# A change to a kernel

A Trainium2 kernel in raw Bass. Each change is traced through the code before it is run; then its result is given, and at the end why.

## The inputs

From the reference program:

~~~python
D_MODEL = 1024
BATCH = 1
SEQ = 256
DEPTH = 2
GRID_W = 64
CTX_LEN = 256
EPS = 1e-6
A_WIDTH = 512
A_GROUPS = 4
A_GROUP_DIM = A_WIDTH // A_GROUPS
A_CHUNK = 128
B_HEADS = 8
B_Q_LORA = 384
B_KV_LORA = 256
B_NOPE = 64
B_ROPE = 32
B_VDIM = 64
B_BLOCK = 128
ROPE_BASE = 10000.0
ROPE_FREQS = B_ROPE // 4
MLA_SCALE = (B_NOPE + B_ROPE) ** -0.5
C_HEADS = 8
C_HEAD = 64
C_WIDTH = C_HEADS * C_HEAD
C_DECAY_LORA = 64
C_AAA_LORA = 64
C_GATE_LORA = 128
C_N_DIR = 2
C_GN_EPS = 64e-5
DECAY_SCALE = 0.6065306597126334
B_COLS = B_Q_LORA + B_KV_LORA + B_ROPE
C_COLS = 3 * C_WIDTH + C_N_DIR * C_DECAY_LORA + C_N_DIR * C_AAA_LORA + C_GATE_LORA
A_COLS = 2 * A_WIDTH
G_COLS = 3 * D_MODEL
IN_COLS = B_COLS + C_COLS + A_COLS + G_COLS
Q_SL = slice(0, B_Q_LORA)
KV_SL = slice(B_Q_LORA, B_Q_LORA + B_KV_LORA)
KR_SL = slice(B_Q_LORA + B_KV_LORA, B_COLS)
C_SL = slice(B_COLS, B_COLS + C_COLS)
A_SL = slice(B_COLS + C_COLS, B_COLS + C_COLS + A_COLS)
N_EXPERTS = 16
TOP_K = 2
~~~

The reference program's inputs, by name, type and shape:

~~~text
x: float32 [1, 256, 1024]
c: float32 [1, 1024]
ctx: float32 [1, 256, 1024]
c_ctx: float32 [1024]
mod_w: float32 [2, 1024, 6144]
mod_b: float32 [2, 6144]
norm1_g: float32 [2, 1024]
norm2_g: float32 [2, 1024]
w_in: float32 [2, 1024, 6688]
a_v_gain: float32 [2, 512]
a_ws: float32 [2, 4, 128, 128]
a_bs: float32 [2, 4, 128]
b_q_norm: float32 [2, 384]
b_w_uq: float32 [2, 384, 768]
b_kv_norm: float32 [2, 256]
b_w_ukv: float32 [2, 256, 1024]
c_mu: float32 [2, 1920]
c_w0: float32 [2, 2, 512]
c_w2: float32 [2, 2, 64, 512]
c_a0: float32 [2, 2, 512]
c_a2: float32 [2, 2, 64, 512]
c_g2: float32 [2, 128, 512]
c_k_k: float32 [2, 512]
c_k_a: float32 [2, 512]
c_r_k: float32 [2, 8, 64]
c_gn_g: float32 [2, 512]
c_gn_b: float32 [2, 512]
w_up_a: float32 [2, 512, 1024]
w_up_b: float32 [2, 512, 1024]
w_up_c: float32 [2, 512, 1024]
w_o: float32 [2, 1024, 1024]
router_w: float32 [1024, 16]
router_b: float32 [16]
moe_w1: float32 [2, 16, 1024, 512]
moe_w3: float32 [2, 16, 1024, 512]
moe_w2: float32 [2, 16, 512, 1024]
final_g: float32 [1024]
~~~

## The kernel

This version passes the check below. Parts that the changes do not touch are left out, as marked.

~~~python
from contextlib import ExitStack
import numpy as np
import concourse.bass as bass
from concourse import mybir
F32 = mybir.dt.float32
ACT = mybir.ActivationFunctionType
ALU = mybir.AluOpType
AX = mybir.AxisListType
P = 128
DEPTH = 2
D = 1024
KT = D // P
# ... lines 13 to 25 left out
CW = 512
CH = 64
STEPS = TOK // CH
HS = 4
HU = 2
NE, NG, EPG, DE = 16, 4, 4, 512
# ... lines 32 to 37 stand in the diff
ZR, ZK, ZV, ZKK, ZW, ZA, ZG = 0, 4, 8, 12, 16, 17, 18
(C_ID, C_ONE, C_BONE, C_NDT, C_MS, C_MI, C_ND, C_NO, C_S00, C_S01, C_S10, C_S11, C_TRI, C_IOTA) = range(14)
NCONST = 14
def constants():
    c = np.zeros((NCONST, P, P), np.float32)
    row = np.arange(P)
    d, t = row // CH, row % CH
    same = d[:, None] == d[None, :]
    fwd = d[:, None] == 0
    before = np.where(fwd, t[:, None] < t[None, :], t[:, None] > t[None, :]) & same
    equal = np.eye(P, dtype=bool)
# ... lines 49 to 51 left out
    c[C_TRI] = row[:, None] < row[None, :]
    c[C_IOTA] = row[None, :]
# ... lines 54 to 56 left out
    c[C_NDT] = -(before & block).astype(np.float32)
    c[C_ND] = c[C_NDT].T
    c[C_NO] = -(before & ~block).astype(np.float32).T
# ... lines 60 to 63 left out
    return np.ascontiguousarray(c.transpose(1, 0, 2))
def small_constants():
    s = np.zeros((P, 2 + P + 16 + 4), np.float32)
# ... lines 67 to 70 left out
    s[:16, 2 + P:2 + P + 16] = np.eye(16)
    s[:, 2 + P + 16:] = [4.0, 3.0, 2.0, 1.0]
    return s
def rope_tables():
    nf = ROPE // 4
    tok = np.arange(LAT)
    pos = np.stack([tok // 64, tok % 64], 0).astype(np.float32)
    inv = np.power(np.float32(10000.0), -np.arange(nf, dtype=np.float32) / nf)
    out = np.zeros((P, 2, LAT), np.float32)
    for ax in range(2):
        ang = pos[ax][None, :] * inv[:, None]
        for half in range(2):
            r = ax * 2 * nf + half * nf
            out[64 + r:64 + r + nf, 0] = np.cos(ang)
            out[96 + r:96 + r + nf, 1] = np.sin(ang) * (-1.0 if half == 0 else 1.0)
    return out
SHARED = {
    "products_of_inverse": "p_nt2 p_n2 p_nt3 p_n4 p_nt4 p_x4 p_n8 p_x8 p_h p_ht p_x p_ht2 p_ht3 p_tt",
    "products_of_chain": "p_r p_u p_s p_o turned gram tokens_turned logits cums",
    "products_of_attention": "q_made k_made v_made scores prob_turned attended zb_summed",
    "products_of_rest": "norm_summed kk_summed read yc_turned mixed routed mod_turned row_turned placed",
# ... lines 92 to 104 stand in the diff
}
SEMAPHORE = {n: g for g, names in SHARED.items() for n in names.split()}
class Signals:
    def __init__(self, ctx, nc, known):
        self.ctx, self.nc, self.known = ctx, nc, known
        self.sems, self.count, self.at = {}, {}, {}
    def sem(self, name):
        name = SEMAPHORE.get(name, name)
        if name not in self.sems:
            self.sems[name] = self.ctx.enter_context(self.nc.semaphore(name))
            self.count[name] = 0
        return self.sems[name]
    def out(self, name, *key, by=1):
        s = self.sem(name)
        shared = SEMAPHORE.get(name, name)
        self.count[shared] += by
        self.at[(name, *key)] = self.count[shared]
        return s, by
    def skip(self, name, n):
        self.sem(name)
        self.count[name] += n
    def got(self, name, *key):
        value = self.known[(name, *key)] if self.known is not None else 1
        return self.sem(name), value
# ... lines 129 to 136 stand in the diff
        yield ("zb", l, i), w["zb"][l, i], SLOT
    for i in range(4):
        yield ("uq", l, i), w["uq"][l, i], 768
    yield ("uk", l, 0), w["uk"][l], SLOT
    yield ("uv", l, 0), w["uv"][l], SLOT
    for i in range(4):
        yield ("zu", l, i), w["zu"][l, i], SLOT
    for i in range(4):
        yield ("zv", l, i), w["zv"][l, i], SLOT
    for j in range(KT):
        for g in range(3):
            yield ("gate", l, j, g), w["gate"][l, g * KT + j], SLOT
        yield ("up", l, j, 0), w["up"][l, j, :, 0:1024], SLOT
        yield ("up", l, j, 1), w["up"][l, j, :, 1024:1536], 512
    for j in range(KT):
        yield ("wo", l, j), w["wo"][l, j], SLOT
def build(nc, w, out, known):
    with ExitStack() as ctx:
        def sb(name, shape):
            return ctx.enter_context(nc.sbuf_tensor(name, shape, F32))
        sg = Signals(ctx, nc, known)
        OUT, GOT = sg.out, sg.got
        x = sb("x", [P, KT, TOK])
        h = sb("h", [P, KT, TOK])
        y = sb("y", [P, 12, TOK])
        ring = sb("ring", [P, RING, SLOT])
        con = sb("con", [P, NCONST, P])
        small = sb("small", [P, 150])
        vec = sb("vec", [P, NVEC])
        rep = sb("rep", [P, 4, CW])
        lora = sb("lora", [P, 3, CW])
        misc = sb("misc", [P, 2, CW])
        bias2 = misc[0:2, :, :]
        cs = misc[:, 0, :].rearrange("p (a t) -> p a t", a=2)
        bs = sb("bs", [P, 4, P])
        ws = sb("ws", [P, 4, P])
        rw = sb("rw", [P, KT, NE])
        rb = sb("rb", [P, NE])
# ... lines 175 to 180 stand in the diff
        st = sb("st", [P, 64])
        rt = sb("rt", [P, 512])
        arena = sb("arena", [P, 24640])
        passes = ctx.enter_context(nc.sbuf_tensor("passes", [P, 1], mybir.dt.int32))
        ps = ctx.enter_context(nc.psum_tensor("ps", [P, 8, 512], F32))
        def C(i):
            return con[:, i, :]
        def view(at, *dims):
            n = int(np.prod(dims))
            a = arena[:, at:at + n]
            if len(dims) == 2:
                return a.rearrange("p (a b) -> p a b", b=dims[1])
            if len(dims) == 3:
                return a.rearrange("p (a b c) -> p a b c", b=dims[1], c=dims[2])
            return a
        sq = view(0, 8, 512)
        zc = view(0, 19, 512)
        osb = view(9728, STEPS, 520)
        state = view(13888, HEADS, HD)
        MB = 14400
        class Unit:
            def __init__(self, s):
                def mat(i, n=1):
                    return view(MB + (20 * s + i) * HU * P, n * HU, P)
                self.m = [mat(i) for i in range(4)]
                self.mb, self.mg, self.ma, self.mr = self.m
                self.ar = view(MB + (20 * s + 4) * HU * P, HU, 2 * P)
# ... lines 208 to 221 left out
        raw = view(MB, 2, 2, 258)
        shs = view(MB + 1100, 2, 2, 256)
        kks = view(MB + 2200, 2, 512)
        zq = view(0, 5, 512)
        qt = view(2560, HEADS, 512)
        kt_ = view(6656, HEADS, 512)
        vt = view(10752, 4, 512)
        pr = view(12800, 2, 2, 512)
        prt = view(14848, 2, 1024)
        rtmp = view(16896, 2, 2, 256)
        rsq = view(17920, 2, 512)
        ut = view(0, 4, 512)
        vg = view(2048, 4, 512)
        at = view(4096, 4, 512)
# ... lines 236 to 242 stand in the diff
        htok = y[:, 0:8, :].rearrange("p (n a) t -> p n (a t)", a=2)
        xg = [hb[:, u * 1024:(u + 1) * 1024] for u in range(2)]
        pk = [hb[:, 2048 + u * 512:2560 + u * 512].rearrange("p (n s) -> p n s", s=CAP) for u in range(2)]
        back = [hb[:, 3072 + u * 512:3584 + u * 512] for u in range(2)]
        het = [y[:, 8 + u, :] for u in range(2)]
# ... lines 248 to 255 left out
        x_final = {}
        loads = [q for l in range(DEPTH) for q in stream(l, w)]
        slot_of = {key: i % RING for i, (key, _, _) in enumerate(loads)}
        def t0_of(l):
            return CTX if l == DEPTH - 1 else 0
# ... lines 261 to 263 left out
        def keep0(l, c):
            return l < DEPTH - 1 or c >= STEPS // 2
# ... lines 266 to 271 left out
        def attention_pairs(l):
            return [(s, hh) for s in (range(2) if l < DEPTH - 1 else range(1, 2)) for hh in range(HEADS)]
        block = ctx.enter_context(nc.Block())
        @block.sync
        def _(sp):
            sp.dma_start(x[:, :, :], w["x"]).then_inc(*OUT("x_in", by=16))
            for dst, name in ((con[:, :, :], "con"), (small[:, :], "small"), (cs[64:P, :, :], "cs"), (rw[:, :, :], "rw"),
# ... lines 279 to 292 stand in the diff
                        for dst, name in ((vec[:, :], "vec"), (rep[:, :, :], "rep"), (lora[:, :, :], "lora"),
                                          (bias2[:, :, :], "bias2"), (bs[:, :, :], "bs"), (ws[:, :, :], "ws")):
                            sp.dma_start(dst, w[name][l]).then_inc(*OUT("param_in", l, by=16))
                sp.wait_ge(*GOT(f"x_added{l}", KT - 1))
                sp.wait_ge(*GOT("norm_summed", l, 1))
                sp.wait_ge(*GOT("passes_set", l))
                passes_sp = sp.value_load(passes[0:1, 0:1], min_val=1, max_val=TOK // CAP)
                x_final[l, "sp"] = passes_sp * (NE * KT) + KT
                pairs13 = w["w13"][l].rearrange("(i u) p k n -> i u p k n", u=2)
                pairs2 = w["w2"][l].rearrange("(i u) p k n -> i u p k n", u=2)
                with sp.Fori(0, passes_sp, 1) as p:
                    sp.wait_ge(sg.sem(f"x_added{l}"), p * (NE * KT) + KT)
                    for u in range(2):
                        sp.dma_start(w13[:, u, :, :], pairs13[0, u]).then_inc(sg.sem(f"w13_in{u}{l}"), 16)
                        sp.dma_start(w2[:, u, :, :], pairs2[0, u]).then_inc(sg.sem(f"w2_in{u}{l}"), 16)
                    with sp.Fori(0, NE // 2 - 1, 1) as i:
                        for u in range(2):
                            sp.wait_ge(sg.sem(f"y_done{l}"), p * NE + i * 2 + (u + 1))
                            sp.dma_start(w13[:, u, :, :], pairs13[1:][i, u]).then_inc(sg.sem(f"w13_in{u}{l}"), 16)
                            sp.dma_start(w2[:, u, :, :], pairs2[1:][i, u]).then_inc(sg.sem(f"w2_in{u}{l}"), 16)
            sp.wait_ge(*GOT("out_ready",))
            sp.dma_start(out, h[:, :, 0:LAT]).then_inc(*OUT("out_stored", by=16))
            sp.wait_ge(*GOT("out_stored"))
        @block.tensor
        def _(pe):
            def weights(*key):
                pe.wait_ge(*GOT(f"slot{slot_of[key]}", *key))
                return ring[:, slot_of[key], :]
            def norm(l, which):
                t0 = 0 if l < DEPTH and which == 0 else CTX if l == DEPTH else t0_of(l)
                if which == 1:
                    pe.wait_ge(*GOT(f"x_added{l}", KT - 1))
                for k in range(KT):
                    pe.wait_ge(*GOT("squared", l, which, k))
                    mm = pe.matmul(ps[:, 7, t0:], C(C_ONE), sq[:, k, t0:], start=(k == 0), stop=(k == KT - 1))
                mm.then_inc(*OUT("norm_summed", l, which))
            def full(dst, wt, rhs, n, t0):
                for k in range(n):
                    mm = pe.matmul(dst, wt[:, k * P:(k + 1) * P], rhs[:, k, t0:TOK], start=(k == 0), stop=(k == n - 1))
                return mm
# ... lines 333 to 339 stand in the diff
                        wt = weights("mod", l, 4 * n + q)
                        for i in range(2):
                            k = 2 * q + i
# ... lines 343 to 349 stand in the diff
                mm.then_inc(*OUT("mod_turned", l))
            def rwkv_inputs(l):
                pe.wait_ge(*GOT("param_in", l))
                pe.wait_ge(*GOT("h_done", l, 0))
                pe.wait_ge(*GOT("mod_ready", l))
                for i in range(15):
                    wt = weights("zc", l, i)
                    if i >= 2:
                        pe.wait_ge(*GOT("raw_copied", l, i - 2))
                    full(ps[:, i % 2, :], wt, h, KT, 0).then_inc(*OUT("chunk_used", "zc", l, i))
                for f in range(4):
                    pe.wait_ge(*GOT("kk_squared", l, f))
                    if f >= 2:
                        pe.wait_ge(*GOT("kk_rooted", l, f - 2))
# ... lines 364 to 403 left out
            def rwkv_unit(l, c, s, u):
# ... lines 405 to 470 left out
                if c == 0:
                    pe.wait_ge(*GOT("state_clear", l))
# ... lines 473 to 502 left out
            def rwkv_readout(l):
                pe.wait_ge(*GOT("zg_done", l))
# ... lines 505 to 577 left out
            def attention(l):
# ... lines 579 to 595 left out
                for n, (s, hh) in enumerate(pairs):
# ... lines 597 to 608 left out
                    if n >= 2:
                        pe.wait_ge(*GOT("yb_kept", l, n - 2))
# ... lines 611 to 614 left out
            def gmlp(l):
                t0 = t0_of(l)
                pe.wait_ge(*GOT("yb_kept", l, len(attention_pairs(l)) - 1))
                pe.wait_ge(*GOT("yb_kept", l, len(attention_pairs(l)) - 2))
# ... lines 619 to 637 left out
            def merge(l):
# ... lines 639 to 641 left out
                for j in range(KT):
                    for g in range(3):
# ... lines 644 to 646 left out
                        full(ps[:, g, t0:TOK], wt, h, KT, t0).then_inc(*OUT("chunk_used", "gate", l, j, g))
                    for g in range(3):
# ... lines 649 to 656 left out
                        if g:
                            mm.then_inc(*OUT("chunk_used", "up", l, j, g // 2))
                pe.wait_ge(*GOT("merged", l, KT - 1, 4))
                for j in range(KT):
                    wt = weights("wo", l, j)
                    if j >= 2:
                        pe.wait_ge(*GOT(f"x_added{l}", j - 2))
                    full(ps[:, 6 + j % 2, t0:TOK], wt, mg, KT, t0).then_inc(*OUT("chunk_used", "wo", l, j))
            def router(l):
                t0 = t0_of(l)
                pe.wait_ge(*GOT("h_done", l, 1))
# ... lines 668 to 688 left out
            def experts(l):
                t0 = t0_of(l)
                tiles = range(t0 // P, NT)
                def S(name):
                    return sg.sem(f"{name}{l}")
# ... lines 694 to 696 left out
                with pe.Fori(0, n_passes, 1) as p:
                    with pe.Fori(0, NE // 2, 1) as j:
# ... lines 699 to 724 left out
                        for u in range(2):
# ... lines 726 to 733 left out
                            if u == 0:
                                pe.wait_ge(S("x_added"), n * KT + KT)
# ... lines 736 to 740 left out
                        for u in range(2):
                            pe.wait_ge(S("ye_kept"), n + (u + 1))
                            pe.wait_ge(S("back_kept"), n + (u + 1))
                            for d in range(KT):
                                if u or d >= 2:
                                    pe.wait_ge(S("x_added"), n * KT + (KT + KT * u + d - 1))
# ... lines 747 to 753 stand in the diff
                rwkv_readout(l)
                attention_inputs(l)
                attention(l)
                gmlp(l)
                merge(l)
# ... lines 759 to 761 left out
            norm(DEPTH, 0)
        @block.scalar
        def _(act):
            def A_(o, i, f, **kw):
                return act.activation(o, i, f, **kw)
            def norm(l, which):
                t0 = 0 if l < DEPTH and which == 0 else CTX if l == DEPTH else t0_of(l)
                for k in range(KT):
                    if which == 1:
                        act.wait_ge(*GOT(f"x_added{l}", k))
                        if k == 0:
                            act.wait_ge(*GOT("chunk_used", "wo", l, KT - 1))
                    elif l:
                        act.wait_ge(sg.sem(f"x_added{l - 1}"), x_final[l - 1, "act"])
                    else:
                        act.wait_ge(*GOT("x_in"))
                    A_(sq[:, k, t0:], x[:, k, t0:], ACT.Square).then_inc(*OUT("squared", l, which, k))
                act.wait_ge(*GOT("norm_summed", l, which))
                act.wait_ge(*GOT("eps_set"))
                A_(rt[:, t0:], ps[:, 7, t0:], ACT.Sqrt, bias=eps[:, 0:1], scale=1.0 / D).then_inc(*OUT("norm_rooted", l, which))
                if l == DEPTH:
                    return
                for k in range(KT):
                    act.wait_ge(*GOT("x_scaled", l, which, k))
                    for s in range(t0 // CTX, 2):
                        v = h[:, k, s * CTX:(s + 1) * CTX]
                        ins = A_(v, v, ACT.Identity, scale=gain[:, which, k, s:s + 1],
                                bias=mod[:, 24 * which + k, s:s + 1])
                        ins.then_inc(*(OUT("h_done", l, which) if k == KT - 1 and s == 1 else OUT("h_part", l, which, k, s)))
            def copy(o, i):
                return A_(o, i, ACT.Copy)
            def rwkv_inputs(l):
                for i in range(15):
                    act.wait_ge(*GOT("chunk_used", "zc", l, i))
                    if i == 0:
                        act.wait_ge(*GOT("raw_clear", l))
                    if i >= 2:
                        act.wait_ge(*GOT("z_mixed", l, i - 2))
                    copy(raw[:, i % 2, :, 1:257], ps[:, i % 2, :].rearrange("p (s t) -> p s t", s=2)) \
                        .then_inc(*OUT("raw_copied", l, i))
                for f in range(4):
                    act.wait_ge(*GOT("kk_clamped", l, f))
                    A_(kks[:, f % 2, :], kks[:, f % 2, :], ACT.Sqrt).then_inc(*OUT("kk_rooted", l, f))
# ... lines 805 to 809 left out
            def rwkv_step(l, c, s):
# ... lines 811 to 813 left out
                if c == 0:
                    act.wait_ge(*GOT("lora_clear", l))
                    act.wait_ge(*GOT("z_mixed", l, 13))
# ... lines 817 to 827 left out
                for q in range(2):
                    A_(t.tok[q], ps[:, C_, q * 256:(q + 1) * 256], ACT.Tanh, scale=0.5).then_inc(*OUT("tanhed", *k, q))
# ... lines 830 to 835 left out
                A_(t.tok[4], ps[:, D_, 0:256], ACT.Exp, scale=DECAY).then_inc(*OUT("exps", *k, 0))
                A_(t.tok[3], ps[:, D_, 256:512], ACT.Exp, scale=-DECAY).then_inc(*OUT("exps", *k, 1))
                A_(t.tok[2], ps[:, D_, 0:256], ACT.Exp, scale=-DECAY).then_inc(*OUT("exps", *k, 2))
                A_(t.end, ps[:, C_, 0:HS], ACT.Exp, scale=-DECAY).then_inc(*OUT("exps", *k, 3))
                yield
            def rwkv_unit(l, c, s, u):
# ... lines 842 to 845 left out
                def keep(name, src, bank, dst):
                    act.wait_ge(*GOT(src, *k))
                    copy(dst, ps[:, bank, 0:HU * P].rearrange("p (h t) -> p h t", t=P)).then_inc(*OUT(name, *k))
# ... lines 849 to 888 left out
            def rwkv_readout(l):
                A_(zc[:, ZG, :], zc[:, ZG, :], ACT.Sigmoid).then_inc(*OUT("zg_done", l))
                for i in range(t0_of(l) // P, NT):
                    act.wait_ge(*GOT("var_done", l, i))
                    A_(st[:, 16:24], st[:, 16:24], ACT.Sqrt, bias=eps[:, 1:2], scale=1.0 / HD).then_inc(*OUT("var_rooted", l, i))
# ... lines 894 to 896 left out
            def attention_inputs(l):
# ... lines 898 to 901 left out
                for i in range(5):
# ... lines 903 to 905 left out
                    A_(rsq[:, i % 2, :], zq[:, i, :], ACT.Square).then_inc(*OUT("zb_squared", l, i))
                for i, (bank, n) in enumerate(((2, QL), (3, KVL))):
                    act.wait_ge(*GOT("zb_summed", l, 2 if i == 0 else 4))
                    A_(pr[:, 0, i, :], ps[:, bank, :], ACT.Sqrt, bias=eps[:, 0:1], scale=1.0 / n).then_inc(*OUT("zb_rooted", l, i))
# ... lines 910 to 918 left out
            def attention(l):
                pairs = attention_pairs(l)
                def probabilities(n):
# ... lines 922 to 928 left out
                    for q in range(2):
                        A_(pr[:, n % 2, q, 0:nk * P], ps[:, n % 2 * 2 + q, 0:nk * P], ACT.Exp, scale=MLA_SCALE,
                          bias=st[:, 32 + n % 2 * 8 + q:33 + n % 2 * 8 + q],
                          accum_out=st[:, 34 + n % 2 * 8 + q:35 + n % 2 * 8 + q]).then_inc(*OUT("prob", l, n, q))
                def keep(n):
# ... lines 934 to 942 left out
                    copy(y[r, 4 + hh // 2, s * CTX:(s + 1) * CTX], ps[r, 6 + n % 2, 0:256]).then_inc(*OUT("yb_kept", l, n))
# ... lines 944 to 948 left out
            def gmlp(l):
                t0 = t0_of(l)
                for i in range(4):
                    act.wait_ge(*GOT("chunk_used", "zu", l, i))
                    A_(ut[:, i, t0:], ps[:, 4 + i % 2, t0:], ACT.Gelu_apprx_tanh).then_inc(*OUT("u_gelu", l, i))
                act.wait_ge(*GOT("chunk_used", "zv", l, 3))
                for t in range(t0 // P, NT):
                    A_(vg[:, t, :], ps[:, t, :], ACT.Gelu_apprx_tanh).then_inc(*OUT("v_gelu", l, t))
                for t in range(t0 // P, NT):
                    act.wait_ge(*GOT("v_gelu", l, t))
                    if t > t0 // P:
                        act.wait_ge(*GOT("v_sq", l, t - 1))
                    A_(vsq, vg[:, t, :], ACT.Square, accum_out=st[:, 48 + t:49 + t]).then_inc(*OUT("v_sq", l, t))
                act.wait_ge(*GOT("v_sq", l, NT - 1))
                A_(st[:, 52 + t0 // P:56], st[:, 48 + t0 // P:52], ACT.Sqrt, bias=eps[:, 0:1], scale=1.0 / CW) \
# ... lines 964 to 969 stand in the diff
                        if j >= 2:
                            act.wait_ge(*GOT("merged", l, j - 2, 4))
                        elif j == 0 and g == 0:
                            act.wait_ge(*GOT("ya_done", l, 3))
                        A_(sgm[:, j % 2, g, t0:], ps[:, g, t0:], ACT.Sigmoid).then_inc(*OUT("gated", l, j, g))
            def experts(l):
                t0 = t0_of(l)
                def S(name):
                    return sg.sem(f"{name}{l}")
                act.wait_ge(*GOT("routed", l))
                A_(score[:, t0 // P:, :], ps[:, 6, t0 // P * NE:NT * NE].rearrange("p (t e) -> p t e", e=NE), ACT.Sigmoid) \
# ... lines 981 to 987 left out
                x_final[l, "act"] = n_passes * (NE * KT) + KT
                with act.Fori(0, n_passes, 1) as p:
                    with act.Fori(0, NE // 2, 1) as j:
# ... lines 991 to 996 left out
                        for u in range(2):
                            act.wait_ge(S("h13_done"), n + (u + 1))
                            A_(sil[u], ps[:, 3, :], ACT.Silu).then_inc(S("silu_done"), 1)
                        for u in range(2):
                            act.wait_ge(S("he_turned"), n + (u + 1))
                            copy(het[u], ps[:, 2, :]).then_inc(S("het_kept"), 1)
                            act.wait_ge(S("y_done"), n + (u + 1))
# ... lines 1004 to 1018 stand in the diff
                rwkv_readout(l)
                attention_inputs(l)
                attention(l)
                gmlp(l)
                merge(l)
                norm(l, 1)
                experts(l)
            norm(DEPTH, 0)
        @block.vector
        def _(dve):
# ... lines 1029 to 1032 left out
            def norm(l, which):
                t0 = 0 if l < DEPTH and which == 0 else CTX if l == DEPTH else t0_of(l)
                V.wait_ge(*GOT("norm_rooted", l, which))
                V.reciprocal(rt[:, t0:], rt[:, t0:]).then_inc(*OUT("norm_rs", l, which))
                V.wait_ge(*GOT("norm_rs", l, which))
                for k in range(KT):
                    if l == DEPTH:
                        V.scalar_tensor_tensor(out=h[:, k, 0:LAT], in0=x[:, k, CTX:], scalar=vec[:, V_FG + k:V_FG + k + 1],
# ... lines 1041 to 1058 stand in the diff
            def rwkv_inputs(l):
                V.wait_ge(*GOT("x_scaled", l, 0, KT - 1))
                V.memset(view(MB, 1032), 0.0).then_inc(*OUT("raw_clear", l))
                V.memset(rt[:, :], 0.0).then_inc(*OUT("lora_clear", l))
                V.memset(state, 0.0).then_inc(*OUT("state_clear", l))
                V.wait_ge(*GOT("mod_ready", l))
                where = list(range(12)) + [ZW, ZA, ZG]
                for i in range(15):
                    V.wait_ge(*GOT("raw_copied", l, i))
                    if i >= 2:
                        V.wait_ge(*GOT("z_mixed", l, i - 2))
                    r, s_ = raw[:, i % 2, :, :], shs[:, i % 2, :, :]
                    TT(s_, r[:, :, 0:256], r[:, :, 2:258], ALU.add).then_inc(*OUT("z_sides", l, i))
                    V.wait_ge(*GOT("z_sides", l, i))
                    V.tensor_scalar(s_, s_, mu2[:, 0, i:i + 1], None, ALU.mult).then_inc(*OUT("z_half", l, i))
                    V.wait_ge(*GOT("z_half", l, i))
                    V.scalar_tensor_tensor(out=zc[:, where[i], :].rearrange("p (s t) -> p s t", s=2), in0=r[:, :, 1:257],
                                           scalar=mu2[:, 1, i:i + 1], in1=s_, op0=ALU.mult, op1=ALU.add) \
                        .then_inc(*OUT("z_mixed", l, i))
                V.wait_ge(*GOT("z_mixed", l, 14))
                for f in range(4):
                    V.tensor_scalar(zc[:, ZKK + f, :], zc[:, ZK + f, :], vec[:, V_KK + f:V_KK + f + 1], None, ALU.mult) \
                        .then_inc(*OUT("kk_raw", l, f))
                for f in range(4):
                    V.wait_ge(*GOT("kk_raw", l, f))
                    if f >= 2:
                        V.wait_ge(*GOT("kk_done", l, f - 2))
                    TT(kks[:, f % 2, :], zc[:, ZKK + f, :], zc[:, ZKK + f, :], ALU.mult).then_inc(*OUT("kk_squared", l, f))
# ... lines 1087 to 1089 left out
                    V.wait_ge(*GOT("kk_rooted", l, f))
                    V.reciprocal(kks[:, f % 2, :], kks[:, f % 2, :]).then_inc(*OUT("kk_inv", l, f))
                    V.wait_ge(*GOT("kk_inv", l, f))
                    TT(zc[:, ZKK + f, :], zc[:, ZKK + f, :], kks[:, f % 2, :], ALU.mult).then_inc(*OUT("kk_done", l, f))
                V.wait_ge(*GOT("kk_done", l, 3))
                for s in range(2):
                    V.memset(view(MB + 20 * s * HU * P, 4 * HU * P), 0.0).then_inc(*OUT("blocks_clear", l))
# ... lines 1097 to 1101 left out
            def rwkv_step(l, c, s):
                k = (l, c, s)
                t = units[s]
                T = t.tok
# ... lines 1106 to 1112 left out
                V.tensor_copy(T[5], v).then_inc(*OUT("v_kept", *k))
                V.wait_ge(*GOT("tanhed", *k, 1))
                both = y[:, 0:2, own]
                V.tensor_scalar(both, both, 0.5, 0.5, ALU.mult, ALU.add).then_inc(*OUT("sig_done", *k))
                yield
                V.wait_ge(*GOT("sig_done", *k))
                TT(T[6], kk, T[1], ALU.mult).then_inc(*OUT("kka", *k))
# ... lines 1120 to 1125 left out
                TT(T[1], r, T[7], ALU.mult).then_inc(*OUT("bonus_a", *k))
                V.wait_ge(*GOT("bonus_a", *k))
                V.wait_ge(*GOT("exps", *k, 0))
                TT(T[6], T[6], T[4], ALU.mult).then_inc(*OUT("operand", *k, 0))
                TT(T[7], T[7], T[4], ALU.mult).then_inc(*OUT("operand", *k, 1))
                V.wait_ge(*GOT("exps", *k, 2))
                TT(T[3], kk, T[3], ALU.mult).then_inc(*OUT("operand", *k, 2))
                TT(T[2], r, T[2], ALU.mult).then_inc(*OUT("operand", *k, 3))
                TT(T[1], T[1], rep[:, 1, own], ALU.mult).then_inc(*OUT("bonus_b", *k))
# ... lines 1135 to 1138 left out
            def rwkv_unit(l, c, s, u):
# ... lines 1140 to 1156 left out
                TT(t.q, ps[:, C_:C_ + 2, :].rearrange("p b (h t) -> p (b h) t", t=2 * P)[:, :, P:],
                   C(C_MI).unsqueeze(1).to_broadcast([P, 2 * HU, P]), ALU.mult).then_inc(*OUT("masked", *k, 2))
# ... lines 1159 to 1164 left out
                TT(t.ma, bank(C_), t.x1, ALU.add).then_inc(*OUT("x2_done", *k))
# ... lines 1166 to 1168 left out
                TT(t.mr, bank(C_), t.ma, ALU.add).then_inc(*OUT("x4_done", *k))
# ... lines 1170 to 1172 left out
                TT(t.xt, bank(B), t.mr, ALU.add).then_inc(*OUT("xt_done", *k))
# ... lines 1174 to 1180 left out
                TT(t.nt4, bank(C_), t.nt4, ALU.add).then_inc(*OUT("w_done", *k))
# ... lines 1182 to 1187 left out
                TT(s_, ps[:, C_, 0:HU * HD].rearrange("p (h v) -> p h v", v=HD), s_, ALU.add).then_inc(*OUT("state_sum", *k))
# ... lines 1189 to 1193 left out
            def rwkv_readout(l):
                for i in range(t0_of(l) // P, NT):
                    def spread(a):
                        return a.unsqueeze(2).to_broadcast([P, HEADS, HD])
# ... lines 1198 to 1201 left out
                    V.tensor_reduce(st[:, 8:16], heads(ps[:, 0, :]), AX.X, ALU.add).then_inc(*OUT("ro", l, i, 0))
# ... lines 1203 to 1205 left out
                    TT(b, heads(ps[:, 2, :]), spread(st[:, 24:32]), ALU.mult).then_inc(*OUT("ro", l, i, 3))
                    V.wait_ge(*GOT("ro", l, i, 2))
                    TT(a, heads(ps[:, 0, :]), spread(st[:, 8:16]), ALU.subtract).then_inc(*OUT("ro", l, i, 4))
# ... lines 1209 to 1211 left out
                    V.tensor_reduce(st[:, 16:24], heads(tok[:, 2, :]), AX.X, ALU.add).then_inc(*OUT("var_done", l, i))
# ... lines 1213 to 1215 left out
                    TT(a, a, spread(st[:, 16:24]), ALU.mult).then_inc(*OUT("ro", l, i, 7))
# ... lines 1217 to 1221 left out
            def attention_inputs(l):
# ... lines 1223 to 1231 left out
                def rope(src, dst, name, *key):
                    b = rtmp[64:96, :, :, :]
                    TT(b[:, 0, 0, :], src[96:128, CTX:], cs[96:128, 1, :], ALU.mult).then_inc(*OUT("rope_sin", name, *key))
                    TT(b[:, 1, 0, :], src[64:96, CTX:], cs[64:96, 0, :], ALU.mult).then_inc(*OUT("rope_cos", name, *key))
                    V.wait_ge(*GOT("rope_cos", name, *key))
# ... lines 1237 to 1242 left out
                V.tensor_copy(kt_[64:96, 1:HEADS, :], kt_[64:96, 0:1, :].to_broadcast([32, HEADS - 1, TOK])) \
# ... lines 1244 to 1250 left out
            def attention(l):
                pairs = attention_pairs(l)
# ... lines 1253 to 1274 left out
            def gmlp(l):
# ... lines 1276 to 1283 left out
                for g in range(4):
                    V.wait_ge(*GOT("mixed", l, g))
                    o = at[:, g, t0:].rearrange("p (t i) -> p t i", i=P)
                    n = NT - t0 // P
                    V.scalar_tensor_tensor(out=o, in0=ps[:, 4 + g, t0:].rearrange("p (t i) -> p t i", i=P),
                                           scalar=vec[:, V_AVG + g:V_AVG + g + 1],
                                           in1=bs[:, g:g + 1, :].to_broadcast([P, n, P]), op0=ALU.mult, op1=ALU.add) \
                        .then_inc(*OUT("mix_biased", l, g))
                    V.wait_ge(*GOT("mix_biased", l, g))
# ... lines 1293 to 1299 stand in the diff
                    for g in range(3):
                        s_ = sgm[:, j % 2, g, t0:]
                        TT(s_ if g else o, ps[:, 3 + g, t0:], s_, ALU.mult).then_inc(*OUT("merged", l, j, g))
                    for g in (1, 2):
                        V.wait_ge(*GOT("merged", l, j, g + 1))
                        TT(o, o, sgm[:, j % 2, g, t0:], ALU.add).then_inc(*OUT("merged", l, j, 2 + g))
                for j in range(KT):
                    V.wait_ge(*GOT("chunk_used", "wo", l, j))
                    for s in range(t0 // CTX, 2):
                        r = slice(s * CTX, (s + 1) * CTX)
                        ins = V.scalar_tensor_tensor(out=x[:, j, r], in0=ps[:, 6 + j % 2, r], scalar=mod[:, 16 + j, s:s + 1],
                                                     in1=x[:, j, r], op0=ALU.mult, op1=ALU.add)
                    ins.then_inc(*OUT(f"x_added{l}", j))
            def router(l):
# ... lines 1314 to 1319 left out
                dec = rank.unsqueeze(1).to_broadcast([P, G, EPG])
# ... lines 1321 to 1326 left out
                def over(i, e=EPG):
                    return m[:, i, 0:G].unsqueeze(2).to_broadcast([P, G, e])
# ... lines 1329 to 1335 left out
                run(TT(sel[:, a:, :], score[:, a:, :], rb[:, :].unsqueeze(1).to_broadcast([P, n, NE]), ALU.add))
                top(grp(sel), 0, grp(first))
                run(V.scalar_tensor_tensor(out=grp(pick), in0=grp(first), scalar=-1e30, in1=grp(sel), op0=ALU.mult, op1=ALU.add))
                top(grp(pick), 1, grp(second))
                run(TT(m[:, 2, 0:G], m[:, 0, 0:G], m[:, 1, 0:G], ALU.add))
                def rows(i):
                    return m[:, i, 0:G].rearrange("p (t g) -> p t g", g=NG)
                dg = rank.unsqueeze(1).to_broadcast([P, n, NG])
                def wide(i):
                    return m[:, i, 0:n].unsqueeze(2).to_broadcast([P, n, NG])
# ... lines 1346 to 1350 left out
                run(TT(grp(first), grp(first), grp(second), ALU.add))
# ... lines 1352 to 1368 left out
            def experts(l):
# ... lines 1370 to 1372 left out
                def S(name):
                    return sg.sem(f"{name}{l}")
# ... lines 1375 to 1379 left out
                with V.Fori(0, n_passes, 1) as p:
                    V.wait_ge(S("x_added"), p * (NE * KT) + KT)
                    V.tensor_scalar(slots, slots, float(CAP), None, ALU.add).then_inc(S("slots_moved"), 1)
                    V.wait_ge(S("slots_moved"), p + 1)
                    with V.Fori(0, NE // 2, 1) as j:
# ... lines 1385 to 1397 left out
                        for u in range(2):
                            for d in range(KT):
                                V.wait_ge(S("scattered"), n * KT + (KT * u + d + 1))
                                V.wait_ge(S("x_added"), n * KT + (KT * u + d + 1))
# ... lines 1402 to 1406 left out
                                ins.then_inc(S("x_added"), 1)
# ... lines 1408 to 1425 left out
        def _(pool):
# ... lines 1427 to 1430 left out
            def run(ins, *key):
                ins.then_inc(*OUT(*key))
# ... lines 1433 to 1453 left out
            def rwkv_unit(l, c, s, u):
# ... lines 1455 to 1475 left out
                run(pool.tensor_tensor(t.x1, t.x1, t.b, ALU.add), "x1b_done", *k)
# ... lines 1477 to 1482 left out
                run(pool.tensor_tensor(t.nt4, t.nt, eye, ALU.add), "w1_done", *k)
# ... lines 1484 to 1486 left out
                run(pool.tensor_tensor(t.nt4, t.nt4, t.n4, ALU.add), "w2_done", *k)
# ... lines 1488 to 1492 left out
            for l in range(DEPTH):
                in_turn(lambda s: rwkv_flow(l, s))
        return sg.at
def layout(i):
    def chunk(wt):
        k, n = wt.shape[-2:]
        a = np.moveaxis(wt.reshape(wt.shape[:-2] + (k // P, P, n)), -3, -2)
        return a.reshape(a.shape[:-2] + (k // P * n,))
    def chunks(wt):
        L_, k, n = wt.shape
        a = wt.reshape(L_, k // P, P, n // P, P).transpose(0, 3, 2, 1, 4)
        return a.reshape(L_, n // P, P, k)
    def cols(v):
        return v.reshape(-1, P).T
    def per(f):
        return np.stack([f(l) for l in range(DEPTH)])
    swap = np.array([a * 16 + (1 - b) * 8 + f for a in range(2) for b in range(2) for f in range(8)])
# ... lines 1510 to 1513 left out
    zb = np.concatenate([w_in[:, :, :QL + KVL], kr, kr, kr, kr[:, :, swap]], -1)
    a0 = b_cols + c_cols
    uq = i["b_w_uq"].reshape(DEPTH, QL, HEADS, QK)
    uq = np.concatenate([uq, uq[..., NOPE + swap]], -1).reshape(DEPTH, 3, P, 4, 2, P).transpose(0, 3, 2, 4, 1, 5)
    ukv = i["b_w_ukv"].reshape(DEPTH, 2, P, HEADS, NOPE + VD)
    up = np.stack([i["w_up_a"], i["w_up_b"], i["w_up_c"]], 1).reshape(DEPTH, 3, 4, P, KT, P)
    zv = w_in[:, :, a0 + CW:a0 + 2 * CW].reshape(DEPTH, 4, 2, P, CW).transpose(0, 1, 3, 2, 4)
    ones = np.ones((1, P, 1), np.float32)
    def spread(v):
        return np.broadcast_to(v, (P,) + v.shape)
    xs = np.concatenate([i["ctx"][0], i["x"][0]], 0)
    d = {
        "x": xs.T.reshape(KT, P, TOK).transpose(1, 0, 2),
        "cc": np.stack([i["c_ctx"], i["c"][0]], -1).reshape(KT, P, 2).transpose(1, 0, 2),
# ... lines 1528 to 1534 stand in the diff
        "uk": ukv[..., :NOPE].transpose(0, 2, 3, 1, 4).reshape(DEPTH, P, SLOT),
        "uv": ukv[..., NOPE:].transpose(0, 2, 1, 3, 4).reshape(DEPTH, P, SLOT),
        "zu": chunks(w_in[:, :, a0:a0 + CW]),
        "zv": zv.reshape(DEPTH, 4, P, SLOT),
        "gate": chunks(w_in[:, :, a0 + 2 * CW:]),
        "up": up.transpose(0, 4, 3, 1, 2, 5).reshape(DEPTH, KT, P, 1536),
        "wo": chunks(i["w_o"]),
        "w13": np.concatenate([i["moe_w1"], i["moe_w3"]], -1).reshape(DEPTH, NE, KT, P, 2 * DE).transpose(0, 1, 3, 2, 4),
        "w2": i["moe_w2"].reshape(DEPTH, NE, 4, P, D).transpose(0, 1, 3, 2, 4),
        "vec": per(lambda l: np.concatenate([cols(i[n][l]) for n in ("norm1_g", "norm2_g", "mod_b", "b_q_norm", "b_kv_norm",
                                             "a_v_gain", "c_mu", "c_k_k")] + [cols(i["final_g"])], 1)),
        "rep": per(lambda l: spread(np.stack([i["c_k_a"][l], i["c_r_k"][l].reshape(-1), i["c_gn_g"][l], i["c_gn_b"][l]]))),
        "lora": per(lambda l: np.stack([i["c_w2"][l].reshape(P, CW), i["c_a2"][l].reshape(P, CW), i["c_g2"][l]], 1)),
        "bias2": per(lambda l: np.stack([i["c_w0"][l], i["c_a0"][l]], 1)),
        "bs": per(lambda l: spread(i["a_bs"][l])),
        "ws": i["a_ws"].transpose(0, 3, 1, 2),
    }
    return {k: np.ascontiguousarray(v) for k, v in d.items()}
def kernel(**inputs):
    import concourse.bacc as bacc
    from concourse.bass_utils import run_bass_kernel_spmd as run
    arrays = layout({k: np.asarray(v) for k, v in inputs.items()})
    known = None
    for _ in range(2):
# ... lines 1559 to 1563 left out
    return r.results[0]["out"].transpose(2, 1, 0).reshape(1, LAT, D)
~~~

## The check

Each version is built for the chip and then run in the instruction-level simulator with its race detector on. The run must end, and the outputs must be finite and agree with the reference within bounds. A version can fail by a data race, a semaphore race, a deadlock, NaN or inf, wrong values, a read of memory that it has not written, or a refusal by the build. The simulator fills memory that was never written with NaN and refuses most reads of bytes that still belong to an earlier tile.

## Change 1, to the kernel above

~~~diff
--- before.py
+++ after.py
@@ -32,6 +32,7 @@
 RING = 4
 SLOT = 1024
 CAP = P
+MOD_ROWS = 16 + 16 + 48
 FAR = 4096.0
 V_N1, V_N2, V_MODB, V_QN, V_KVN, V_AVG, V_MU, V_KK, V_FG = 0, 8, 16, 64, 67, 69, 73, 88, 92
 NVEC = 100
@@ -92,13 +93,13 @@
     "inverse_kept_by_act": "n2_kept n4_kept nt4_kept n8_kept h_kept x_kept ht2_kept tt_kept ar_kept bg_in",
     "chain_kept_by_act": "r_kept u_kept o_kept exps tanhed lora_in",
     "attention_by_act": "zb_kept zb_squared zb_rooted q_kept k_kept v_stored prob pt_kept yb_kept",
-    "inputs_by_act": "squared norm_rooted h_done h_part raw_copied kk_rooted cond_ready zg_done mod_row",
+    "inputs_by_act": "squared norm_rooted h_done h_part raw_copied kk_rooted cond_ready crow_ready zg_done mod_row",
     "readout_by_act": "var_rooted yc_kept",
     "gmlp_by_act": "u_gelu v_gelu v_sq v_rooted scored gated row_kept",
     "inverse_by_dve": "nt2_kept x2_done x4_done xt_done ht_kept w_done masked bg_kept",
     "chain_by_dve": "sig_done kka kd_half kd_done bonus_a bonus_b bonus_kept operand state_sum state_new v_kept",
     "attention_by_dve": "zb_inv zb_scaled rope_sin rope_cos kr_ctx q_mid kr_made kr_spread q_roped max_raw max_done sum_inv prob_scaled",
-    "inputs_by_dve": "norm_rs x_scaled mod_sum mod_step mod_ready raw_clear lora_clear state_clear z_sides z_half z_mixed kk_raw "
+    "inputs_by_dve": "norm_rs x_scaled mod_sum mod_step mod_rest mod_ready raw_clear lora_clear state_clear z_sides z_half z_mixed kk_raw "
                      "kk_squared kk_clamped kk_inv kk_done blocks_clear eps_half eps_set out_ready",
     "readout_by_dve": "ro var_done yc_done v_inv v_normed mix_biased ya_done merged route mask_done",
     "step_by_pool": "staged ar_in x1_done x1b_done w1_done w2_done",
@@ -129,8 +130,9 @@
     def base(self, name, *key):
         return self.known[(name, *key)] if self.known is not None else 1
 def stream(l, w):
-    for j in range(48):
-        yield ("mod", l, j), w["mod"][l, j], SLOT
+    if l == 0:
+        for j in range(16):
+            yield ("mod", l, j), w["mod"][j], SLOT
     for i in range(15):
         yield ("zc", l, i), w["zc"][l, i], SLOT
     for i in range(6):
@@ -175,6 +177,7 @@
         cc = sb("cc", [P, KT, 2])
         ca = sb("ca", [P, KT, 2])
         mod = sb("mod", [P, 48, 2])
+        mod_next = sb("mod_next", [P, 48, 2])
         gain = sb("gain", [P, 2, KT, 2])
         mu2 = sb("mu2", [P, 2, 15])
         eps = sb("eps", [P, 2])
@@ -236,7 +239,9 @@
         vsq = view(6144, 512)
         mg = view(0, KT, 512)
         sgm = view(4096, 2, 3, 512)
-        mt = view(7168, 512)
+        mring = view(8192, 4, 1024)
+        crow = view(12288, 2, 1024)
+        mprod = view(14336, 2, 1024)
         w13 = view(0, 2, KT, 1024)
         w2 = view(16384, 2, 4, 1024)
         hb = h[:, :, :].rearrange("p k t -> p (k t)")
@@ -279,14 +284,24 @@
                               (rb[:, :], "rb"), (cc[:, :, :], "cc")):
                 sp.dma_start(dst, w[name]).then_inc(*OUT("const_in", by=16))
             n = 0
+            row = 0
             for l in range(DEPTH):
                 while n < len(loads) and loads[n][0][1] == l:
                     key, src, size = loads[n]
+                    if key == ("gate", 0, 0, 0):
+                        sp.wait_ge(*GOT("yb_kept", 0, len(attention_pairs(0)) - 1))
+                        sp.dma_start(crow, w["crow"]).then_inc(*OUT("crow_in", by=16))
+                    if l == 0 and key[0] in ("gate", "up"):
+                        for _ in range(MOD_ROWS // (5 * KT)):
+                            if row >= 4:
+                                sp.wait_ge(*GOT("mod_row_used", row - 4, 1))
+                            sp.dma_start(mring[:, row % 4, :], w["mrow"][row]).then_inc(*OUT("mod_row_in", row, by=16))
+                            row += 1
                     if n >= RING:
                         sp.wait_ge(*GOT("chunk_used", *loads[n - RING][0]))
                     sp.dma_start(ring[:, n % RING, 0:size], src).then_inc(*OUT(f"slot{n % RING}", *key, by=16))
                     n += 1
-                    if key == ("mod", l, 5):
+                    if key == (("mod", 0, 5) if l == 0 else ("zc", l, 3)):
                         if l:
                             sp.wait_ge(sg.sem(f"x_added{l - 1}"), x_final[l - 1, "sp"])
                             sp.wait_ge(sg.sem(f"slots_moved{l - 1}"), passes_sp)
@@ -333,7 +348,7 @@
             def modulation(l):
                 pe.wait_ge(*GOT("cond_ready"))
                 pe.wait_ge(*GOT("const_in"))
-                for n in range(12):
+                for n in range(4):
                     if n >= 2:
                         pe.wait_ge(*GOT("mod_row", l, n - 2))
                     for q in range(4):
@@ -343,7 +358,7 @@
                             mm = pe.matmul(ps[0:2, 1 + n % 2, :], ca[:, k, :], wt[:, i * 512:(i + 1) * 512],
                                            start=(k == 0), stop=(k == KT - 1))
                         mm.then_inc(*OUT("chunk_used", "mod", l, 4 * n + q))
-                for j in range(48):
+                for j in range(16):
                     if j % 4 == 0:
                         pe.wait_ge(*GOT("mod_row", l, j // 4))
                     mm = pe.transpose(ps[:, 0, 2 * j:2 * j + 2], y[0:2, j // 4, j % 4 * P:(j % 4 + 1) * P], con[0:2, C_ID, 0:2])
@@ -747,7 +762,8 @@
                                 pe.matmul(ps[:, 5 + d % 2, t0:TOK], ye[u][:, d // 4, d % 4 * P:(d % 4 + 1) * P],
                                           back[u][:, t0:TOK], start=True, stop=True).then_inc(S("scattered"), 1)
             for l in range(DEPTH):
-                modulation(l)
+                if l == 0:
+                    modulation(l)
                 norm(l, 0)
                 rwkv_inputs(l)
                 in_turn(lambda s: rwkv_flow(l, s))
@@ -964,6 +980,9 @@
                     .then_inc(*OUT("v_rooted", l))
             def merge(l):
                 t0 = t0_of(l)
+                if l == 0:
+                    act.wait_ge(*GOT("crow_in"))
+                    A_(crow, crow, ACT.Silu).then_inc(*OUT("crow_ready"))
                 for j in range(KT):
                     for g in range(3):
                         act.wait_ge(*GOT("chunk_used", "gate", l, j, g))
@@ -1004,15 +1023,14 @@
                             b = (5, 3)[u]
                             copy(ye[u], ps[:, b:b + 2, :]).then_inc(S("ye_kept"), 1)
             def modulation(l):
-                if l:
-                    act.wait_ge(sg.sem(f"x_added{l - 1}"), x_final[l - 1, "act"])
-                for n in range(12):
+                for n in range(4):
                     act.wait_ge(*GOT("chunk_used", "mod", l, 4 * n + 3))
                     copy(y[0:2, n, :], ps[0:2, 1 + n % 2, :]).then_inc(*OUT("mod_row", l, n))
             act.wait_ge(*GOT("const_in"))
             A_(ca[:, :, :], cc[:, :, :], ACT.Silu).then_inc(*OUT("cond_ready"))
             for l in range(DEPTH):
-                modulation(l)
+                if l == 0:
+                    modulation(l)
                 norm(l, 0)
                 rwkv_inputs(l)
                 in_turn(lambda s: rwkv_flow(l, s))
@@ -1041,18 +1059,40 @@
                                                in1=rt[:, t0:], op0=ALU.mult, op1=ALU.mult).then_inc(*OUT("out_ready"))
                     else:
                         TT(h[:, k, t0:], x[:, k, t0:], rt[:, t0:], ALU.mult).then_inc(*OUT("x_scaled", l, which, k))
+            def mod_bias(a, b):
+                return vec[:, V_MODB + a:V_MODB + b].unsqueeze(2).to_broadcast([P, b - a, 2])
+            def norm_gain(q):
+                m, g = ((8, V_N1), (32, V_N2))[q]
+                return V.scalar_tensor_tensor(out=gain[:, q, :, :], in0=mod[:, m:m + 8, :], scalar=1.0,
+                                              in1=vec[:, g:g + 8].unsqueeze(2).to_broadcast([P, 8, 2]),
+                                              op0=ALU.add, op1=ALU.mult)
+            def modulation_rows(j):
+                share = MOD_ROWS // KT
+                for row in range(j * share, (j + 1) * share):
+                    dst = mod[:, 16 + row, :] if row < 32 else mod_next[:, row - 32, :]
+                    V.wait_ge(*GOT("mod_row_in", row))
+                    for s in range(2):
+                        if row:
+                            V.wait_ge(*GOT("mod_row_used", row - 1, s))
+                        V.tensor_tensor_reduce(mprod[:, s, :], mring[:, row % 4, :], crow[:, s, :], 1.0, 0.0,
+                                               ALU.mult, ALU.add, dst[:, s:s + 1]).then_inc(*OUT("mod_row_used", row, s))
+                    if row == 31:
+                        V.wait_ge(*GOT("mod_row_used", row, 1))
+                        TT(mod[:, 16:48, :], mod[:, 16:48, :], mod_bias(16, 48), ALU.add).then_inc(*OUT("mod_rest"))
+                        V.wait_ge(*GOT("mod_rest"))
+                        norm_gain(1).then_inc(*OUT("mod_step", 0, 1))
             def modulation(l):
                 V.wait_ge(*GOT("param_in", l))
-                V.wait_ge(*GOT("mod_turned", l))
                 if l:
                     V.wait_ge(sg.sem(f"x_added{l - 1}"), x_final[l - 1, "dve"])
-                TT(mod[:, :, :], ps[:, 0, 0:96].rearrange("p (j s) -> p j s", s=2),
-                   vec[:, V_MODB:V_MODB + 48].unsqueeze(2).to_broadcast([P, 48, 2]), ALU.add).then_inc(*OUT("mod_sum", l))
+                    TT(mod[:, :, :], mod_next[:, :, :], mod_bias(0, 48), ALU.add).then_inc(*OUT("mod_sum", l))
+                else:
+                    V.wait_ge(*GOT("mod_turned", l))
+                    TT(mod[:, 0:16, :], ps[:, 0, 0:32].rearrange("p (j s) -> p j s", s=2), mod_bias(0, 16),
+                       ALU.add).then_inc(*OUT("mod_sum", l))
                 V.wait_ge(*GOT("mod_sum", l))
-                for q, (m, g) in enumerate(((8, V_N1), (32, V_N2))):
-                    V.scalar_tensor_tensor(out=gain[:, q, :, :], in0=mod[:, m:m + 8, :], scalar=1.0,
-                                           in1=vec[:, g:g + 8].unsqueeze(2).to_broadcast([P, 8, 2]),
-                                           op0=ALU.add, op1=ALU.mult).then_inc(*OUT("mod_step", l, q))
+                for q in range(1 if l == 0 else 2):
+                    norm_gain(q).then_inc(*OUT("mod_step", l, q))
                 mu = vec[:, V_MU:V_MU + 15]
                 V.tensor_scalar(mu2[:, 0, :], mu, 0.5, None, ALU.mult).then_inc(*OUT("mod_step", l, 2))
                 V.tensor_scalar(mu2[:, 1, :], mu, -1.0, 1.0, ALU.mult, ALU.add).then_inc(*OUT("mod_ready", l))
@@ -1293,7 +1333,11 @@
                     TT(y[:, g, t0:], at[:, g, t0:], ut[:, g, t0:], ALU.mult).then_inc(*OUT("ya_done", l, g))
             def merge(l):
                 t0 = t0_of(l)
+                if l == 0:
+                    V.wait_ge(*GOT("crow_ready"))
                 for j in range(KT):
+                    if l == 0:
+                        modulation_rows(j)
                     V.wait_ge(*GOT("chunk_used", "up", l, j, 1))
                     V.wait_ge(*GOT("gated", l, j, 2))
                     o = mg[:, j, t0:]
@@ -1528,7 +1572,9 @@
         "con": constants(), "small": small_constants(), "cs": rope_tables()[64:],
         "rw": i["router_w"].reshape(KT, P, NE).transpose(1, 0, 2),
         "rb": spread(i["router_b"]),
-        "mod": i["mod_w"].reshape(DEPTH, 4, 2, P, 12, 512).transpose(0, 4, 1, 3, 2, 5).reshape(DEPTH, 48, P, SLOT),
+        "mod": i["mod_w"][0, :, :2048].reshape(4, 2, P, 4, 512).transpose(3, 0, 2, 1, 4).reshape(16, P, SLOT),
+        "mrow": np.concatenate([i["mod_w"][0].T.reshape(48, P, D)[16:], i["mod_w"][1].T.reshape(48, P, D)]),
+        "crow": spread(np.stack([i["c_ctx"], i["c"][0]])),
         "zc": chunks(w_in[:, :, b_cols:a0]),
         "zb": chunks(zb),
         "uq": uq.reshape(DEPTH, 4, P, 768),
~~~

### Trace

1. The hunks, in order.
- `MOD_ROWS = 80`.
- Semaphore groups: `crow_ready` joins `inputs_by_act` and `mod_rest` joins `inputs_by_dve`. `crow_in`, `mod_row_in` and `mod_row_used` join no group.
- `stream`: 16 `mod` chunks for layer 0 only, in place of 48 per layer.
- New SBUF tensor `mod_next`, 96 floats.
- Arena views: `mt` goes; `mring` 8192..12288, `crow` 12288..14336 and `mprod` 14336..16384 arrive.
- SP: a `crow` DMA, two `mrow` DMAs per gate/up key of layer 0, and a new trigger for the parameter loads.
- PE: modulation of 4 blocks and 16 transposes, for layer 0 only.
- ACT: Silu on `crow` in `merge(0)`; modulation for layer 0 only; one wait removed.
- DVE: `mod_bias`, `norm_gain`, `modulation_rows`, a rewritten `modulation`, and a call per `j` in `merge(0)`.
- `layout`: `mod` recut; `mrow` and `crow` added.

2. Does SBUF still fit? x, h, ring: 49152 bytes. y: 24576. con 7168, small 600, vec 400, rep 8192, lora 6144, misc 4096, bs and ws 4096, rw 512, rb 64. The lines from `cc` to `eps` add 768, and st and rt add 2304. The arena is 98560 and passes 4. The sum is 206636, and `mod_next` makes it 207020. The Trainium skill gives about 208 KiB, 212992 bytes, so there is room.

3. Are the arena views free when written? `mring` lies over `kt_` (6656..10752) and `vt` (10752..12800); `crow` over `vt` and `pr`; `mprod` over `pr` and `prt`. SP waits on `yb_kept` for the last layer-0 pair before the first of these DMAs. That copy follows the attended product of pair 15, and its count on the shared ACT semaphore includes all earlier ACT increments of that group. In gmlp, `at` ends at 6144 and `vsq` at 6656. In merge, `sgm` ends at 7168. All of these lie below 8192. Later, `w13` covers 0..16384, but its load waits on `x_added0` KT-1, which DVE increments after all eight `modulation_rows` calls.

4. Row counts. Layer 0 has 24 gate keys and 16 up keys, and `80 // 40` is 2, so 80 rows are sent. DVE takes `80 // 8` = 10 rows per `j`. Five keys per `j` carry exactly 10. Row 31 falls in j=3 and row 79 in j=7.

5. Can SP and DVE lock each other? For j=0, rows 0..3 go out with no row wait. Row 4 waits for use of row 0, which DVE reaches after `ya_done`. Rows 8 and 9 go out at `up(0,1)`, before that key's own ring wait; the preceding `up(0,0)` load waits only for `zv` 3.
For j=1, rows 18 and 19 follow the `up(1,0)` load, which waits for use of `up(0,1)`. DVE itself waited for that use before finishing j=0. For j=7 the relation is the same: the last rows need use of `up(6,1)`. The printed waits close no cycle.

6. Ring reuse of `mring`. Row r goes to slot r % 4 after `mod_row_used` of row r-4, s=1. DVE increments that semaphore once per reduction, so the count covers both reads of the slot. The overwrite is ordered.

7. Does DVE's read of a row wait for that row's DMA? The lines are `OUT("mod_row_in", row, by=16)` and `V.wait_ge(*GOT("mod_row_in", row))`. `sem` maps an ungrouped name to itself, so all 80 DMAs share one semaphore, and row r waits for 16(r+1).
At `gate(0,0)` SP issues row 0 and row 1 with nothing between them but the loop. At `gate(0,1)` rows 2 and 3 follow, with no wait on rows 0 or 1 landing. Four transfers can therefore be in flight on one semaphore. DVE's wait for row 0 needs 16, which 10 increments from row 0 and 6 from row 1 can supply.
Could the issuing queue order them? The Trainium skill says completion is not FIFO per issuing engine, and that a wait for 16(k+1) can pass before DMA k has landed when DMA k+1 shares its semaphore; it asks for one semaphore per in-flight slot.

8. Does any later wait repair this? Row 4 waits for use of row 0, which only bounds the number in flight to four. At a middle row such as 40, rows 41 to 43 may be outstanding while DVE waits for 656. At row 79 no later row exists, so 1280 means everything landed; the earlier waits stay ambiguous. The neighbouring ring names `slot0`..`slot3` separately and waits for `chunk_used` before reusing a slot, so there each semaphore has one transfer in flight. `const_in` and `param_in` record the last key's total, which needs every increment. Row waits have neither property. This is a fault.

9. `crow`. One DMA on `crow_in`, ACT waits for 16, applies Silu in place, and DVE waits for `crow_ready` before row 0. Ordered.

10. The DVE arithmetic. Both inputs of `tensor_tensor_reduce` are fp32 in SBUF starting at partition 0, so they share a quadrant. `mprod[:, s, :]` is rewritten only after the previous row's same `s`. Row 31 waits for its last reduction, adds the bias, waits for `mod_rest`, then forms gain 1. The wo phase reads `mod[:, 16 + j]` later. ACT's norm 1 waits for `x_scaled`, a later count on the same DVE group as `mod_step`. Whether the builder takes these positional arguments cannot be seen here.

11. Removed waits for layer 1. ACT's modulation wait on `x_final` goes, but `norm(1, 0)` holds the same wait before each Square. PE writes bank 7 only after `squared`. PE's `rwkv_inputs` still waits for `mod_ready`.
SP now loads parameters after `zc(1, 3)`: the four ring slots wait for wo chunks 4..7 of layer 0, and the parameter waits follow. PE's use of zc 0 waits for `param_in`, which needs no later chunk. No deadlock. DVE waits for `param_in` before using the new `vec` with `mod_next`.

12. Layout. `mod_w[0].T.reshape(48, P, D)[16:]` gives 32 rows and layer 1 gives 48, matching `16 + row` and `row - 32`. The `mod` recut yields chunk 4n+q with halves i, as PE indexes it. The values are right if every row has landed.

13. Forecast: space, views, counts and values hold. The shared `mod_row_in` semaphore, first at row 0 with row 1 in flight, is a wait that different DMAs' increments can meet. The stale `mring` read that could result is secondary, since the ambiguous wait comes before it. A semaphore race is expected; the remaining doubt is whether the detector treats transfers of one queue as ordered.

Verdict before the run: it fails with a semaphore race (chance of passing: 17 in 100).

### Result

The version failed with a semaphore race.

~~~text
SemaphoreRace: DVE (I-14930) waits for semaphore $110 mod_row_in >= 16, which can be met by SP (I-165) (incremented it to 16) and also by SP (I-170) (incremented it to 64): on hardware the wait may pass after either.
~~~

## Trying a fix

Step 7 found this fault. The message's wait for mod_row_in >= 16 on $110 is DVE's I-14930 for row 0; by count, SP's I-165 is row 0's transfer and I-170, at 64, row 3's. Each mring slot needs its own semaphore.

~~~diff
--- before.py
+++ after.py
@@ -296,5 +296,5 @@
                             if row >= 4:
                                 sp.wait_ge(*GOT("mod_row_used", row - 4, 1))
-                            sp.dma_start(mring[:, row % 4, :], w["mrow"][row]).then_inc(*OUT("mod_row_in", row, by=16))
+                            sp.dma_start(mring[:, row % 4, :], w["mrow"][row]).then_inc(*OUT(f"mod_row_in{row % 4}", row, by=16))
                             row += 1
                     if n >= RING:
@@ -1071,5 +1071,5 @@
                 for row in range(j * share, (j + 1) * share):
                     dst = mod[:, 16 + row, :] if row < 32 else mod_next[:, row - 32, :]
-                    V.wait_ge(*GOT("mod_row_in", row))
+                    V.wait_ge(*GOT(f"mod_row_in{row % 4}", row))
                     for s in range(2):
                         if row:
~~~

Row r + 4 is issued only after mod_row_used of row r, which DVE increments after its wait for row r. Each of the four semaphores thus has one transfer in flight, and its wait counts every increment issued so far. The patch adds three semaphores, and the total in use cannot be counted from the printed lines. A wrong value or another race hidden by the first stop remains possible, but the traced orderings hold, so a pass is likely. Chance of passing: 85 in 100.

The patched version passed the check.

The pass confirms that naming `mod_row_in` by `row % 4` removes the ambiguous wait, that the three added semaphores fit, and that no second fault stops this version; it was not run on a chip. The patch cures the fault and adds no wait: up to four row transfers may still be in flight. It gives up three semaphores and nothing of the change.

## Why change 1 failed

The deciding rule is in the Trainium skill's page "DMA: Bandwidth & Descriptors": each engine posts its own +1, so transfers in flight together must not share a semaphore awaited at an intermediate count. Before the change, every modulation chunk came through `ring`, whose `slot{n % RING}` names and `chunk_used` waits gave each semaphore one transfer at a time. On a chip results could be wrong: the page reports stale reads on trn2 from this arrangement.

The trace in hindsight. Steps 7 and 8 decided it, and both hold. The failed run settles step 13's doubt: the detector does not treat the increments of these transfers on `mod_row_in`, all from one issuing engine, as ordered. The patched version's pass settles step 10's doubt that the builder takes the positional arguments of `tensor_tensor_reduce`. It also reports no deadlock, supporting step 5. Step 3 leans partly on attention lines left out of the print. The stale `mring` read that step 13 calls secondary is the same fault's effect, and the repair removes it.

To carry over. When a change streams DMAs through a ring of slots, count how many can be in flight on each completion semaphore; if an intermediate count is awaited while transfers that it does not count may also be in flight, give each slot its own semaphore, or order each uncounted transfer after the wait or after the counted increments.
